# A change to a kernel

A Trainium2 kernel in Tile. Each change is traced through the code before it is run; then its result is given, and at the end why.

## The inputs

From the reference program:

~~~python
D_MODEL = 1024
BATCH = 1
SEQ = 512
DEPTH = 2
GRID_W = 64
CTX_LEN = 256
N_MIXERS = 4
GROUP_WIDTH = D_MODEL // N_MIXERS
HEAD_DIM = 64
A_HEADS = GROUP_WIDTH // HEAD_DIM
A_KV_HEADS = A_HEADS // 2
WINDOW = 128
BLK = 128
B_HEADS = GROUP_WIDTH // HEAD_DIM
B_QK_DIM = HEAD_DIM // 2
C_HEADS = GROUP_WIDTH // HEAD_DIM
RET_CHUNK = 128
D_HEADS = GROUP_WIDTH // HEAD_DIM
NA_ROWS = 8
NA_COLS = 16
NA_QCB = 16
NA_KCB = 2 * NA_QCB
D_FF = 4 * D_MODEL
ROPE_BASE = 10000.0
EPS = 1e-6
NEG_INF = -1e30
IN_WIDTHS = (A_HEADS * HEAD_DIM, A_KV_HEADS * HEAD_DIM, A_KV_HEADS * HEAD_DIM,
             2 * B_HEADS * B_QK_DIM, 2 * B_HEADS * B_QK_DIM, B_HEADS * HEAD_DIM,
             C_HEADS * HEAD_DIM, C_HEADS * HEAD_DIM, C_HEADS * HEAD_DIM, C_HEADS * HEAD_DIM,
             D_HEADS * HEAD_DIM, D_HEADS * HEAD_DIM, D_HEADS * HEAD_DIM)
IN_WIDTH = sum(IN_WIDTHS)
kernel_name = 'hybrid_parallel_heads_dit_block'
~~~

The reference program's inputs, by name, type and shape:

~~~text
x: float32 [1, 512, 1024]
c: float32 [1, 1024]
ctx: float32 [1, 256, 1024]
c_ctx: float32 [1024]
w_mod: float32 [2, 1024, 6144]
b_mod: float32 [2, 6144]
norm1_g: float32 [2, 1024]
norm2_g: float32 [2, 1024]
w_in: float32 [2, 1024, 3072]
w_out: float32 [2, 1024, 1024]
a_qnorm_g: float32 [2, 64]
a_knorm_g: float32 [2, 64]
a_sink: float32 [2, 4]
b_qnorm_g: float32 [2, 32]
b_knorm_g: float32 [2, 32]
b_lambda_q1: float32 [2, 32]
b_lambda_k1: float32 [2, 32]
b_lambda_q2: float32 [2, 32]
b_lambda_k2: float32 [2, 32]
b_subln_g: float32 [2, 64]
c_decay_fwd: float32 [2, 4]
c_decay_bwd: float32 [2, 4]
c_gn_g: float32 [2, 64]
d_qnorm_g: float32 [2, 64]
d_knorm_g: float32 [2, 64]
d_rpb: float32 [2, 4, 15, 31]
w_mlp1: float32 [2, 1024, 4096]
w_mlp2: float32 [2, 4096, 1024]
~~~

## The kernel

This version passes the check below. Parts that the changes do not touch are left out, as marked.

~~~python
import math
from contextlib import ExitStack
import numpy as np
import concourse.bass as bass
import concourse.tile as tile
from concourse import mybir
from concourse._compat import with_exitstack
F32 = mybir.dt.float32
F32R = mybir.dt.float32r
AF = mybir.ActivationFunctionType
OP = mybir.AluOpType
PSUM = bass.MemoryType.PSUM
D = 1024
NX = 512
NC_ = 256
NT = NX + NC_
DEPTH = 2
DFF = 4096
EPS = 1e-6
NEG = -1e30
KC = 8
SRC_COLS = {'a_q': 0, 'a_k': 256, 'a_v': 384, 'b_q': 512, 'b_k': 768, 'b_v': 1024,
# ... lines 23 to 25 left out
    def add(name, base, cols):
        t.append((name, [SRC_COLS[base] + c for c in cols]))
# ... lines 28 to 37 left out
TILES = in_tiles()
TIDX = {n: i for i, (n, _) in enumerate(TILES)}
COLS = ['n1'] * 8 + ['n2'] * 8 + ['bm'] * 48 + ['aq', 'ak', 'bq', 'bk', 'bs', 'cg', 'dq', 'dk']
CB = {'n1': 0, 'n2': 8, 'bm': 16}
for _i, _n in enumerate(COLS[64:]):
    CB[_n] = 64 + _i
NCOL = len(COLS)
PRE = ['ak', 'av', 'aq0', 'aq1']
LOADS = 'x0 x1 x2 x3 m0 x4 x5 x6 x7 w0 m1 m2 m3 w1 m4 m5 m6 m7'
AHEAD = 12
LAG = 1
TM = 3
LEAD0 = 0.25
LEAD1 = 0.35
MMB = 3
PTB = 2
PSB = 2
POB = 1
ZQ = 5
U3 = 17
MID = 14
WPRI = 15
PB = 7
PTS = 5
WR = 5
WB = 4
BOOST = 0
GRP = 3
CA = 38
CBB = 26
CC = 22
CD = 18
TAILC = 15e3
MODAT = [1, 2, 2, 2, 3, 3]
ORDER = ['a0 b0 b1 c0 c1 d0 d1'] * 2
def weave(units, ins, ats, cost_in, cost_at, tail, lead, boost, extra):
    n = len(units)
    ready = {}
    def fill_stream():
        for i, (x, u) in enumerate(units):
            g = ins[x](u)
            done = 0
            ex = extra(i)
            for c in ex:
                yield i
            try:
                while True:
                    done += next(g)
                    yield i + min(done / cost_in[x], 0.99)
            except StopIteration as e:
                ready[i] = e.value
            yield i + 1.0
        if tail is not None:
            done = 0
            for c in tail:
                done += c
                yield n + done / TAILC
        while True:
            yield 1e9
    fs = fill_stream()
    pos = 0.0
    for i, (x, u) in enumerate(units):
        while i not in ready:
            pos = next(fs)
        done = 0
        g = ats[x](u, *ready[i])
        while True:
            with boost():
                c = next(g, None)
            if c is None:
                break
            done += c
            goal = i + 1 + min(done / cost_at[x], 1.0) + lead
            while pos < goal:
                pos = next(fs)
    if tail is not None:
        for _ in tail:
            pass
@with_exitstack
def body(ctx: ExitStack, tc, A):
    nc = tc.nc
    V, S, G, T, SY = nc.vector, nc.scalar, nc.gpsimd, nc.tensor, nc.sync
    cons = ctx.enter_context(tc.tile_pool(name="cons", bufs=1))
    main = ctx.enter_context(tc.tile_pool(name="main", bufs=1))
    wp = ctx.enter_context(tc.tile_pool(name="wp", bufs=2))
    pp = ctx.enter_context(tc.tile_pool(name="pp", bufs=1, space=PSUM))
    dr = ctx.enter_context(tc.tile_pool(name="dr", bufs=1, space=bass.MemoryType.DRAM))
    cnt = [0]
    def nm(p):
        cnt[0] += 1
        return f"{p}{cnt[0]}"
    def psmm():
        return pp.tile([128, 512], F32, name=nm("mm"), tag="mm", bufs=MMB)
    def pst():
        return pp.tile([128, 512], F32, name=nm("pt"), tag="pt", bufs=PTB)
    def pso():
        return pp.tile([128, 512], F32, name=nm("po"), tag="po", bufs=POB)
    def pss():
        return pp.tile([128, 512], F32, name=nm("ps"), tag="ps", bufs=PSB)
    S.preload_act_table_set("natural_log_exp_and_others")
    ident = cons.tile([128, 128], F32, name="ident")
    SY.dma_start(out=ident, in_=A['ident'])
    gones = {}
    for G, w in ((1, D), (2, 64), (4, 32)):
        t = cons.tile([128, 128], F32, name=f"gones{G}")
        V.memset(t, 0.0)
        r = 128 // G
        for i in range(G):
            V.memset(t[r * i:r * i + r, r * i:r * i + r], 1.0 / w)
        gones[G] = t
    zcol = cons.tile([128, 1], F32, name="zcol")
    V.memset(zcol, 0.0)
    epsc = cons.tile([128, 1], F32, name="epsc")
    V.memset(epsc, EPS)
    colc = cons.tile([128, 2, NCOL], F32, name="colc")
    SY.dma_start(out=colc, in_=A['cols'])
    cc = cons.tile([128, 2, 8], F32, name="cc")
    SY.dma_start(out=cc, in_=A['cc'])
    rowb = cons.tile([128, 2, 12], F32, name="rowb")
    SY.dma_start(out=rowb, in_=A['rowb'][:, :, 0:12])
    ce = cons.tile([128, 2, 8], F32, name="ce")
    S.activation(ce, cc, AF.Exp, scale=-1.0)
    V.tensor_scalar(ce, ce, 1.0, None, op0=OP.add)
    V.reciprocal(ce, ce)
    sil = cons.tile([128, 8, 32], F32, name="sil")
    V.memset(sil, 0.0)
    V.tensor_tensor(sil[:, :, 0:2].rearrange("p k v -> p v k"), ce, cc, op=OP.mult)
    sel4 = cons.tile([128, 2], F32, name="sel4")
    for i in range(4):
        V.tensor_copy(sel4[32 * i:32 * i + 32], ident[32 * i:32 * i + 32, 32 * i:32 * i + 2])
    sel2 = cons.tile([128, 2, 2], F32, name="sel2")
    V.memset(sel2, 0.0)
    for v in range(2):
        V.memset(sel2[:, v, v:v + 1], 1.0)
    sel2r = cons.tile([128, 2, 2], F32R, name="sel2r")
    S.activation(sel2r, sel2, AF.Copy)
    def rstd(ps, sq, e3, n, G):
        for ap, s, l in ps:
            T.matmul(ap, lhsT=gones[G], rhs=sq[:, s:s + l], start=True, stop=True)
        rsqrt(ps, sq, e3, n)
    def rsqrt(ps, sq, e3, n):
        for ap, s, l in ps:
            S.activation(e3[:, s:s + l], ap, AF.Ln, bias=epsc)
        S.activation(e3[:, :n], e3[:, :n], AF.Exp, scale=-0.5)
        S.activation(sq[:, :n], e3[:, :n], AF.Square)
        for ap, s, l in ps:
            V.scalar_tensor_tensor(sq[:, s:s + l], ap, EPS, sq[:, s:s + l], op0=OP.add, op1=OP.mult)
        V.scalar_tensor_tensor(sq[:, :n], sq[:, :n], -3.0, e3[:, :n], op0=OP.add, op1=OP.mult)
    def split(src, hi, lo):
        S.activation(hi, src, AF.Copy)
        V.tensor_tensor(lo, src, hi.bitcast(F32), op=OP.subtract)
    def wload(src, k0=0, k1=8, dst=None):
        res = []
        for a in range(k0, k1, 4):
            n = min(4, k1 - a)
            r = wp.tile([128, 512], F32, name=nm("wr"), tag="wr", bufs=WR)[:, :128 * n]
            SY.dma_start(out=r, in_=src[:, 128 * a:128 * a + 128 * n])
            if dst is not None:
                hi, lo = dst
            else:
                hi = wp.tile([128, 512], F32R, name=nm("wh"), tag="wh", bufs=WB)
                lo = wp.tile([128, 512], F32R, name=nm("wl"), tag="wl", bufs=WB)
            with tc.high_priority(offset=WPRI):
                split(r, hi[:, :128 * n], lo[:, :128 * n])
            res += [(hi[:, 128 * k:128 * k + 128], lo[:, 128 * k:128 * k + 128]) for k in range(n)]
        return res
    xd = None
    def halves(n):
        r = [(0, 512)]
        if n > 512:
            r.append((512, n - 512))
        return r
    def drain(g):
        try:
            while True:
                next(g)
        except StopIteration as e:
            return e.value
    def gemm(w, act, parts):
        outs = [(psmm()[:, :l], s, l) for s, l in parts]
        for p, s, l in outs:
            for k, ((wh, wl), (ah, al)) in enumerate(zip(w, act)):
                T.matmul(p, lhsT=wh, rhs=ah[:, s:s + l], start=(k == 0), stop=False)
                T.matmul(p, lhsT=wh, rhs=al[:, s:s + l], start=False, stop=False)
                T.matmul(p, lhsT=wl, rhs=ah[:, s:s + l], start=False, stop=(k == len(act) - 1))
                if k % 2 == 1:
                    yield 6 * l * 0.43
        return outs
    def u3(p):
        return main.tile([128, 768], F32, name=nm(p), tag="u3", bufs=U3)
    def u3r(p):
        return main.tile([128, 768], F32R, name=nm(p), tag="u3", bufs=U3)
    def zq():
        return main.tile([128, 768], F32, name=nm("zq"), tag="zq", bufs=ZQ)
    def zm():
        return main.tile([128, 768], F32, name=nm("zm"), tag="zm", bufs=2)
    def mod_add(L, modc, p2, cs, n):
        V.tensor_tensor(modc[:, cs, :], p2[:, 0:2 * n].rearrange("p (j v) -> p j v", v=2),
                        colc[:, L, 16:64][:, cs].unsqueeze(2).to_broadcast([128, n, 2]), op=OP.add)
    def mod_mm(p, k, w):
        j = 32 * (k % 4)
        T.matmul(p[j:j + 32], lhsT=sil[:, k, :], rhs=w, start=(k < 4), stop=(k >= 4))
    def mod_cols(L, modc, p, p2, cs, n):
        row = zm()[:, 0:128 * n]
        S.activation(row, p, AF.Copy)
        for j in range(n):
            T.matmul(p2[:, 2 * j:2 * j + 2], lhsT=row[:, 128 * j:128 * j + 128], rhs=sel4, start=True, stop=True)
        mod_add(L, modc, p2, cs, n)
    def mods_first_load(pool, nb):
        res = []
        for a, l in ((0, 768), (768, 768), (1536, 512)):
            r = u3("w0") if nb % 2 else pool.tile([128, 768], F32, name=nm("w0"), tag="P", bufs=PB)
            SY.dma_start(out=r[:, :l], in_=A['wmod0'][nb, :, a:a + l])
            res += [r[:, c:c + 256] for c in range(0, l, 256)]
        return res
    def mods_first(modc, nb, w):
        p = pst()
        for k in range(8):
            mod_mm(p[:, 0:256], k, w[k])
        mod_cols(0, modc, p[:, 0:256], p[:, 256:260], slice(nb, nb + 9, 8), 2)
    def mods_pe(L, modc, blocks):
        for nb in blocks:
            p = psmm()
            for k in range(8):
                r = wp.tile([128, 512], F32, name=nm("wr"), tag="wr", bufs=WR)
                SY.dma_start(out=r, in_=A['wmod'][L, nb, k // 2][:, 512 * (k % 2):512 * (k % 2) + 512])
                mod_mm(p, k, r)
                yield 215
            mod_cols(L, modc, p, pst(), slice(4 * nb, 4 * nb + 4), 4)
            yield 200
    def mods_dve(L, modc, blocks, pool):
        for nb in blocks:
            acc = pool.tile([128, 2, 512], F32, name=nm("acc"), tag="acc", bufs=1)
            for kk in range(4):
                for j in range(2):
                    r = pool.tile([128, 512], F32, name=nm("wm"), tag="wm", bufs=2)
                    SY.dma_start(out=r, in_=A['wmod'][L, nb, kk, :, 512 * j:512 * j + 512])
                    k = 2 * kk + j
                    for v in range(2):
                        if k == 0:
                            V.tensor_scalar(acc[:, v], r, sil[:, k, v:v + 1], None, op0=OP.mult)
                        else:
                            V.scalar_tensor_tensor(acc[:, v], r, sil[:, k, v:v + 1], acc[:, v], op0=OP.mult, op1=OP.add)
                if kk < 3:
                    yield 0
            p = pst()
            for v in range(2):
                parts = [main.tile([128, 768], F32R, name=nm("az"), tag="zq", bufs=ZQ)[:, 0:512] for _ in range(2)]
                split(acc[:, v], *parts)
                for i, a in enumerate(parts):
                    T.matmul(p[0:2, :], lhsT=sel2r[:, v, :], rhs=a, start=(v == i == 0), stop=(v == i == 1))
            row = zm()[0:2, 0:512]
            S.activation(row, p[0:2, :], AF.Copy)
            p2 = pst()
            for j in range(4):
                T.transpose(p2[:, 2 * j:2 * j + 2], row[:, 128 * j:128 * j + 128], ident[0:2, 0:2])
            mod_add(L, modc, p2, slice(4 * nb, 4 * nb + 4), 4)
            yield 0
    def sqacc(acc, x, s, l, first):
        c = slice(s, s + l)
        if first:
            S.activation(acc[:, c], x[:, c], AF.Square)
        else:
            sq = zq()
            S.activation(sq[:, :l], x[:, c], AF.Square)
            V.tensor_tensor(acc[:, c], acc[:, c], sq[:, :l], op=OP.add)
    def nacc():
        return u3("nacc")
    def gains(gs, modc, base, gcol, k, n):
        V.tensor_scalar(gs[:, k:k + n], modc[:, base + 8 + k:base + 8 + k + n, :], 1.0, -0.5, op0=OP.add, op1=OP.mult)
        V.tensor_tensor(gs[:, k:k + n], gs[:, k:k + n], gcol[:, k:k + n].unsqueeze(2).to_broadcast([128, n, 2]), op=OP.mult)
    def norm_stat(acc, s, l):
        y = zm()
        rstd([(pss()[:, :l], 0, l)], acc[:, s:s + l], y, l, 1)
        return acc[:, s:s + l]
    def norm_chunk(h, k, x, y, gs, modc, base, s, l, v):
        c = slice(s, s + l)
        sh = modc[:, base + k, v:v + 1]
        u = zq()
        V.scalar_tensor_tensor(u[:, :l], x[:, c], gs[:, k, v:v + 1], y, op0=OP.mult, op1=OP.mult)
        S.activation(h[k][0][:, c], u[:, :l], AF.Identity, bias=sh)
        V.scalar_tensor_tensor(h[k][1][:, c], u[:, :l], sh, h[k][0][:, c].bitcast(F32), op0=OP.add, op1=OP.subtract)
    def norm_group(h, xts, y, gs, modc, base, s, l, v):
        for k in range(KC):
            norm_chunk(h, k, xts[k], y, gs, modc, base, s, l, v)
            yield
    def htile(p):
        return main.tile([128, 770], F32R, name=nm(p), tag="h", bufs=16)
    def htiles():
        return [(htile("hh"), htile("hl")) for _ in range(KC)]
    def gstile():
        return cons.tile([128, 8, 2], F32, name=nm("gs"), tag="gs", bufs=2)
    def mods_mlp(pool):
        yield from mods_dve(0, modcs[0], (10, 11), pool)
        yield from mods_dve(1, modcs[1], range(12), pool)
    LATCTX = [(0, 512, 0), (512, 256, 1)]
    modcs = [cons.tile([128, 48, 2], F32, name=f"modc{L}") for L in range(DEPTH)]
    for L in range(DEPTH):
        last = L == DEPTH - 1
        nq = NX if last else NT
# ... lines 338 to 340 left out
        modc = modcs[L]
        att = ExitStack()
        ap_ = att.enter_context(tc.tile_pool(name=f"att{L}", bufs=1))
        if L == 0:
            xts = [None] * 8
            xsrc = A['xT']
            w0, pw, pre = {}, {}, {}
            ms = [pss()[:, :l] for _, l, _ in LATCTX]
            def load(what, i):
                if what == 'x':
                    xts[i] = u3("x")
                    SY.dma_start(out=xts[i], in_=A['xT'][:, i, :])
                    sq = zq()
                    S.activation(sq, xts[i], AF.Square)
                    for p, (s, l, _) in zip(ms, LATCTX):
                        T.matmul(p, lhsT=gones[1], rhs=sq[:, s:s + l], start=(i == 0), stop=(i == 7))
                elif what == 'm':
                    w0[i] = mods_first_load(ap_, i)
                else:
                    for j, n in enumerate(PRE):
                        dst = None
                        if i == 1 and j % 2 == 0:
                            t = ap_.tile([128, 1024], F32R, name=nm("wg"), tag="grp", bufs=GRP)
                            dst = t[:, 0:512], t[:, 512:1024]
                        elif i == 1:
                            dst = [ap_.tile([128, 512], F32R, name=nm("wg"), tag="PT", bufs=PTS) for _ in range(2)]
                        pw[n] = pw.get(n, []) + wload(A['win'][0, TIDX[n]], 4 * i, 4 * i + 4, dst)
            def pre_gemm(k, names):
                ah, al = h[k]
                for n in names:
                    wh, wl = pw[n][k]
                    for p, s, l in pre[n]:
                        T.matmul(p, lhsT=wh, rhs=ah[:, s:s + l], start=(k == 0 and s == 0), stop=False)
                        T.matmul(p, lhsT=wh, rhs=al[:, s:s + l], start=False, stop=False)
                        T.matmul(p, lhsT=wl, rhs=ah[:, s:s + l], start=False, stop=(k == 7 and (s == 0 or n in PRE[1::2])))
            order = [(c[0], int(c[1])) for c in LOADS.split()]
            for c in order[:AHEAD]:
                load(*c)
# ... lines 379 to 381 left out
            y = nacc()
            rsqrt([(p, s, l) for p, (s, l, _) in zip(ms, LATCTX)], y, zm(), NT)
            z, zr = zm(), main.tile([128, 768], F32R, name=nm("zr"), tag="zm", bufs=2)
            V.memset(z[:, 0:512], 0.0)
            S.activation(zr[:, 0:512], z[:, 0:512], AF.Copy)
            for i, n in enumerate(PRE):
                if i % 2 == 0:
# ... lines 389 to 408 left out
        def col(n):
            return cl[:, CB[n]:CB[n] + 1]
        gsc = cons.tile([128, 8], F32, name=nm("gsc"), tag="gsc", bufs=2)
        GI = {}
# ... lines 413 to 418 left out
        SY.dma_start(out=lv[:, 0:128], in_=A['rowb'][:, L, 12:140])
        ls = cons.tile([128, 3], F32, name=nm("ls"), tag="ls", bufs=2)
# ... lines 421 to 425 left out
        nlam = cons.tile([128, 1], F32, name=nm("nlam"), tag="nlam", bufs=2)
        V.tensor_scalar(nlam, ls[:, 2:3], -1.0, None, op0=OP.mult)
        lg = cons.tile([128, 8], F32, name=nm("lg"), tag="lg", bufs=2)
        lsg_emit(nc, cons, nm, rb[:, 4:12], lg)
        nlg = cons.tile([128, 8], F32, name=nm("nlg"), tag="nlg", bufs=2)
        V.tensor_scalar(nlg, lg, -1.0, None, op0=OP.mult)
        of = [None] * 8
        def oft(c):
            of[c] = u3("of")
            return of[c]
        def inproj(name, n):
            if name in pre:
                return pre.pop(name)
            return (yield from gemm(wload(A['win'][L, TIDX[name]]), h, halves(n)))
        def perm(ap):
            return ap[:, 0:512].rearrange("p (b r c) -> p r b c", b=4, r=8, c=16)
        def nat(ap):
            return ap.rearrange("p (r b c) -> p r b c", b=4, r=8, c=16)
        HALF = (slice(0, 64), slice(64, 128))
        def qstack(t, n):
            st = (u3r("qs"), u3r("qs"))
            for h, x in enumerate(st):
                a, b = HALF[h], HALF[1 - h]
                S.activation(x[a, :n], t[a, :n], AF.Copy)
                V.tensor_tensor(x[b, :n], t[a, :n], x[a, :n].bitcast(F32), op=OP.subtract)
            return st
        def kstack(t, n):
            st, lo = (u3r("ks"), u3r("ks")), u3r("kl")
            for h, x in enumerate(st):
                a, b = HALF[h], HALF[1 - h]
                S.activation(x[a, :n], t[a, :n], AF.Copy)
                SY.dma_start(out=x[b, :n].bitcast(F32), in_=x[a, :n].bitcast(F32))
                V.tensor_tensor(lo[a, :n], t[a, :n], x[a, :n].bitcast(F32), op=OP.subtract)
            return st, lo
        def parts(t, n):
            hi, lo = u3r("qh"), u3r("ql")
            split(t[:, :n], hi[:, :n], lo[:, :n])
            return hi, lo
        def ropetab(kind):
            t = ap_.tile([128, 2, 512], F32, name=nm("rt"), tag="grp", bufs=GRP)
            SY.dma_start(out=t, in_=A['rope' + kind])
            return t
        def qk(out, name, n, G, tab=None, gc=None, mask=None, permute=False):
            ps = yield from inproj(name, n)
            sq, t = zq(), zq()
            for p, s, l in ps:
                if permute and s == 0:
                    S.activation(perm(sq), nat(p), AF.Square)
                else:
                    S.activation(sq[:, s:s + l], p, AF.Square)
            for p, s, l in ps:
                if tab is not None and s == 0:
                    S.activation(t[:, 0:512], p, AF.Copy, scale=gc)
                    sh = zq()
                    V.stream_shuffle(sh[:, 0:512], t[:, 0:512], mask)
                    V.tensor_tensor(t[:, 0:512], t[:, 0:512], tab[:, 0], op=OP.mult)
                    V.tensor_tensor(sh[:, 0:512], sh[:, 0:512], tab[:, 1], op=OP.mult)
                    V.tensor_tensor(t[:, 0:512], t[:, 0:512], sh[:, 0:512], op=OP.add)
                elif permute and s == 0:
                    S.activation(perm(t), nat(p), AF.Copy, scale=gc)
                else:
                    S.activation(t[:, s:s + l], p, AF.Copy, scale=gc)
            yield 0
            rstd(ps, sq, zq(), n, G)
            yield n * 1.7
            V.tensor_tensor(t[:, :n], t[:, :n], sq[:, :n], op=OP.mult)
            r = out(t, n)
            yield 0
            return r
        def vt(name, permute=False):
            ps = yield from inproj(name, NT)
            raw = zq()
            for p, s, l in ps:
                if permute and s == 0:
                    S.activation(perm(raw), nat(p), AF.Copy)
                else:
                    S.activation(raw[:, s:s + l], p, AF.Copy)
            vv = ap_.tile([128, 2, 6, 128], F32R, name=nm("vv"), tag="v", bufs=2)
            for s, l in halves(NT):
                p = pst()
                j0, nj = s // 128, l // 128
                for j in range(nj):
                    T.transpose(p[:, 128 * j:128 * j + 128], raw[:, s + 128 * j:s + 128 * j + 128], ident)
                pv = p[:, :l].rearrange("p (j h c) -> p h j c", h=2, c=64)
                split(pv, vv[:, :, j0:j0 + nj, 0:64], vv[:, :, j0:j0 + nj, 64:128])
                yield l
            return vv
        def qkmm(o, q, k, h, qs, ks, keys_first):
            (kd, kl), a = k, HALF[h]
            for i, (x, y) in enumerate(((q[h][:, qs], kd[h][:, ks]), (q[h][a, qs], kl[a, ks]))):
                if keys_first:
                    x, y = y, x
                T.matmul(o, lhsT=x, rhs=y, start=(i == 0), stop=(i == 1))
        def pvmm(po, c0, l, vv, hh, t, ph, pl, start, stop):
            if stop:
                T.matmul(po[0:64, c0:c0 + l], lhsT=vv[:, hh, t, 0:64], rhs=pl, start=False, stop=False)
            T.matmul(po[:, c0:c0 + l], lhsT=vv[:, hh, t], rhs=ph, start=start, stop=stop)
            if not stop:
                T.matmul(po[0:64, c0:c0 + l], lhsT=vv[:, hh, t, 0:64], rhs=pl, start=False, stop=False)
        def evac_t(po, l):
            ev = ap_.tile([64, 512], F32, name=nm("ev"), tag="PT", bufs=PTS)
            S.activation(ev[:, :l], po[64:128, :l], AF.Copy)
            return ev
        def ptile():
            return ap_.tile([128, 768], F32, name=nm("P"), tag="P", bufs=PB)
        def smalls():
            return cons.tile([128, 16], F32, name=nm("sm"), tag="sm", bufs=8)
        def ptt():
            return (ap_.tile([128, 512], F32R, name=nm("pth"), tag="PT", bufs=PTS),
                    ap_.tile([128, 512], F32R, name=nm("ptl"), tag="PT", bufs=PTS))
        def rowmax(dst, src, init, acc):
            V.tensor_tensor_reduce(dst, src, zcol.to_broadcast([128, src.shape[-1]]), 1.0, init, OP.add, OP.max, acc)
        def band_pair(items, sinks):
# ... lines 539 to 545 left out
            for i, (n, q, k, h, mask) in enumerate(items):
                win = [] if n >= 4 else [t for t in (n - 1, n, n + 1) if 0 <= t < 4]
                w = 128 * len(win)
                P = ptile()
# ... lines 550 to 571 left out
        nblk = 4 if last else 6
# ... lines 573 to 575 left out
        def grptile():
            return ap_.tile([128, 1024], F32, name=nm("gp"), tag="grp", bufs=GRP)
        def in_a(_):
            tab = ropetab('A')
            k = yield from qk(kstack, 'ak', NT, 2, tab, GI['ak'], m16)
            v = yield from vt('av')
            q = []
            for r in range(2):
                q.append((yield from qk(qstack, f'aq{r}', nq, 2, tab, GI['aq'], m16)))
            return q, k, v
# ... lines 586 to 617 left out
        def headnorm(raw, n):
            sq = zm()
            S.activation(sq[:, :n], raw[:, :n], AF.Square)
            rstd([(pss()[:, :l], s, l) for s, l in halves(n)], sq, zm(), n, 2)
            return sq
        def in_b(u):
            if u == 0:
                tabs['b'] = ropetab('B')
            tab = tabs['b']
            k = yield from qk(parts, f'bk{u}', NT, 4, tab, GI['bk'], m8)
            v = yield from vt(f'bv{u}')
            q = yield from qk(parts, f'bq{u}', nq, 4, tab, GI['bq'], m8)
            return q, k, v
        def at_b(u, q, k, v):
            vv = v
            raw = oft(2 + u)
            for hh in range(2):
                st = []
# ... lines 636 to 644 left out
                for n2 in range(nblk // 2):
# ... lines 646 to 648 left out
                    for n in (2 * n2, 2 * n2 + 1):
# ... lines 650 to 655 left out
                        for j in range(2):
                            P = ptile()
# ... lines 658 to 665 left out
                        for j in range(2):
                            S.activation(Pj[j][:, :nk], Pj[j][:, :nk], AF.Exp, bias=sm[:, 6 + j:7 + j], accum_out=sm[:, 4 + j:5 + j])
                        V.reciprocal(sm[:, 8:10], sm[:, 4:6])
                        V.tensor_scalar(sm[:, 10:11], sm[:, 9:10], nlam, None, op0=OP.mult)
                        S.activation(Pj[0][:, :nk], Pj[0][:, :nk], AF.Copy, scale=sm[:, 8:9])
                        V.scalar_tensor_tensor(Pj[0][:, :nk], Pj[1][:, :nk], sm[:, 10:11], Pj[0][:, :nk], op0=OP.mult, op1=OP.add)
                        Ps.append(Pj[0])
                        yield 330
                    po = pso()
# ... lines 675 to 688 left out
                    ev = evac_t(po, 256)
                    V.tensor_tensor(raw[rows, 256 * n2:256 * n2 + 256], po[0:64, 0:256], ev[:, 0:256], op=OP.add)
            sq = headnorm(raw, nq)
            V.scalar_tensor_tensor(raw[:, :nq], raw[:, :nq], GI['bs'], sq[:, :nq], op0=OP.mult, op1=OP.mult)
        def cqk(out, name, n, sc):
            ps = yield from inproj(name, n)
            t = zq()
            for p, s, l in ps:
                S.activation(t[:, s:s + l], p, AF.Copy, scale=sc)
            return out(t, n)
        def ctables(hd):
            lf, nlb = lg[:, hd:hd + 1], nlg[:, 4 + hd:5 + hd]
            tb = grptile()
            tx = ap_.tile([128, 2, 512], F32, name=nm("tx"), tag="grp", bufs=GRP)
# ... lines 703 to 737 left out
        def at_c(u, q, k, v, gt, nxt):
            vv = v
            raw = oft(4 + u)
            for hh in range(2):
# ... lines 742 to 746 left out
                for part in range(1 if last else 2):
# ... lines 748 to 751 left out
                    for i, t in enumerate(kts):
# ... lines 753 to 760 left out
                        P = ptile()
# ... lines 762 to 766 left out
                    ev = evac_t(po, l)
                    V.tensor_tensor(raw[rows, qs], po[0:64, :l], ev[:, :l], op=OP.add)
            V.tensor_tensor(gt[:, :nq], gt[:, :nq], raw[:, :nq], op=OP.mult)
            sq = headnorm(raw, nq)
            V.tensor_tensor(raw[:, :nq], gt[:, :nq], sq[:, :nq], op=OP.mult)
        def in_d(u):
            k = yield from qk(kstack, f'dk{u}', NT, 2, None, GI['dk'], None, True)
            v = yield from vt(f'dv{u}', True)
            q = yield from qk(qstack, f'dq{u}', nq, 2, None, GI['dq'], None, True)
            return q, k, v
# ... lines 777 to 826 left out
        xnew = [None] * 8
        def out_ac():
            osp = []
            for c in range(6):
                hi, lo = htile("oh"), htile("ol")
                split(of[c][:, :nq], hi[:, :nq], lo[:, :nq])
                osp.append((hi, lo))
            for m in range(8):
                xr = u3("xr")
                SY.dma_start(out=xr[:, :nq], in_=xsrc[:, m, :nq])
                ps = yield from gemm(wload(A['wout'][L, m], 0, 6), osp, halves(nq))
                xnew[m] = u3("x")
                for p, s, l in ps:
                    V.scalar_tensor_tensor(xnew[m][:, s:s + l], p, modc[:, 16 + m, s // 512:s // 512 + 1], xr[:, s:s + l],
                                           op0=OP.mult, op1=OP.add)
                yield 0
        units = [(x[0], int(x[1])) for x in ORDER[L].split()]
        ins = {'a': in_a, 'b': in_b, 'c': in_c, 'd': in_d}
        ats = {'a': at_a, 'b': at_b, 'c': at_c, 'd': at_d}
        per = (7800 if not last else 5200)
        cost_in = {'a': 4.2 * per, 'b': 3.2 * per, 'c': 4.1 * per, 'd': 3.2 * per}
        cost_at = {x: c * (.82 if last else 1) for x, c in {'a': CA * 1e3, 'b': CBB * 1e3, 'c': CC * 1e3, 'd': CD * 1e3}.items()}
        weave(units, ins, ats, cost_in, cost_at, out_ac(), [LEAD0, LEAD1][L], lambda: tc.high_priority(offset=BOOST),
              lambda i: mods_pe(0, modc, [4 + j for j in range(6) if MODAT[j] == i]) if L == 0 else ())
        att.close()
        mlp = ExitStack()
        mp = mlp.enter_context(tc.tile_pool(name=f"mlp{L}", bufs=1))
        def midt(p):
            return mp.tile([128, 768], F32R, name=nm(p), tag="mid", bufs=MID)
# ... lines 856 to 860 left out
        xts = xnew
# ... lines 862 to 865 left out
        ms = [pss()[:, :l] for _, l, _ in parts]
        for m in range(8):
            ps = drain(gemm(wload(A['wout'][L, m], 6, 8), osp, halves(nq)))
            hi, lo = htile("hh"), htile("hl")
            h2.append((hi, lo))
            sq = zq()
            for (p, _, _), mp_, (s, l, v) in zip(ps, ms, parts):
# ... lines 873 to 875 left out
                V.scalar_tensor_tensor(lo[:, s:s + l], xx, gs2[:, m, v:v + 1], hi[:, s:s + l].bitcast(F32), op0=OP.mult, op1=OP.subtract)
                S.activation(sq[:, s:s + l], xx, AF.Square)
                T.matmul(mp_, lhsT=gones[1], rhs=sq[:, s:s + l], start=(m == 0), stop=(m == 7))
            split(modc[:, 24 + m, :], hi[:, nq:nq + 2], lo[:, nq:nq + 2])
        y2 = nacc()
        rsqrt([(p, s, l) for p, (s, l, _) in zip(ms, parts)], y2, zm(), nq)
        if not last:
            xd = dr.tile([128, 8, 768], F32, name="xd")
        md = mods_mlp(mp) if L == 0 else iter(())
        pend = iter(())
        for Q in range(4):
            mid = []
            for f in range(8):
# ... lines 889 to 891 left out
                b1 = cons.tile([128, 2], F32, name=nm("b1"), tag="b1", bufs=4)
# ... lines 893 to 935 left out
def lsg_emit(nc, pool, nm, src, dst):
    V, S = nc.vector, nc.scalar
    n = src.shape[-1]
    def t(p):
        return pool.tile([128, n], F32, name=nm(p), tag="lsg", bufs=8)
    e, s, q, r = t("le"), t("ls"), t("lq"), t("lr")
    V.tensor_scalar(s, src, -1.0, None, op0=OP.mult)
    V.tensor_tensor(s, s, src, op=OP.min)
    S.activation(e, s, AF.Exp)
    V.tensor_scalar(s, e, 2.0, None, op0=OP.add)
    V.reciprocal(s, s)
    V.tensor_tensor(s, s, e, op=OP.mult)
    V.tensor_tensor(q, s, s, op=OP.mult)
# ... lines 949 to 951 left out
        V.tensor_tensor(r, r, q, op=OP.mult)
        V.tensor_scalar(r, r, 2.0 / (2 * i + 1), None, op0=OP.add)
    V.tensor_tensor(r, r, s, op=OP.mult)
    V.tensor_scalar(s, src, 0.0, None, op0=OP.min)
    V.tensor_tensor(dst, s, r, op=OP.subtract)
def _consts():
# ... lines 958 to 961 left out
    def rope(dh, reps):
# ... lines 963 to 973 left out
        return np.ascontiguousarray(np.stack([np.tile(cos, (reps, 1)), np.tile(sin, (reps, 1))], 1))
# ... lines 975 to 986 left out
def _dbias_index():
    bad = 15 * 31
    qr, qc = np.arange(128) // 16, np.arange(128) % 16
    def blk(n, t):
        kr, kc = np.arange(128) // 16, np.arange(128) % 16 + 16 * t
        qcol = qc + 16 * n
        cs = np.clip(qcol - 8, 0, 48)
        dr = kr[None, :] - qr[:, None] + 7
        dc = np.clip(kc[None, :] - qcol[:, None] + 15, 0, 30)
        ok = (kc[None, :] >= cs[:, None]) & (kc[None, :] < cs[:, None] + 16)
        return np.where(ok, dr * 31 + dc, bad)
    return np.concatenate([blk(0, 0), blk(0, 1), blk(1, 0), blk(1, 1), blk(1, 2), blk(3, 2), blk(3, 3)], 1)
def _pack(inp):
# ... lines 1000 to 1016 left out
    w1 = g['w_mlp1'].reshape(DEPTH, 8, 128, 32, 128).transpose(0, 3, 2, 1, 4)
    a['w1'] = np.ascontiguousarray(w1).reshape(DEPTH, 32, 128, 1024)
    w2 = g['w_mlp2'].reshape(DEPTH, 4, 8, 128, 8, 128).transpose(0, 1, 4, 3, 2, 5)
    a['w2'] = np.ascontiguousarray(w2).reshape(DEPTH, 4, 8, 128, 1024)
    wm = g['w_mod'].reshape(DEPTH, 4, 2, 128, 12, 512).transpose(0, 4, 1, 3, 2, 5)
    a['wmod'] = np.ascontiguousarray(wm).reshape(DEPTH, 12, 4, 128, 1024)
    w0 = g['w_mod'][0, :, :2048].reshape(8, 128, 8, 256).transpose(2, 1, 0, 3)
    w0 = w0.reshape(2, 4, 128, 8, 2, 128).transpose(1, 4, 2, 3, 0, 5)
    a['wmod0'] = np.ascontiguousarray(w0).reshape(8, 128, 2048)
    cols = np.zeros((128, DEPTH, NCOL), f)
    for l in range(DEPTH):
# ... lines 1028 to 1030 left out
        for n, src, d in (('aq', 'a_qnorm_g', 64), ('ak', 'a_knorm_g', 64), ('bq', 'b_qnorm_g', 32), ('bk', 'b_knorm_g', 32)):
            v = g[src][l]
            cols[:, l, CB[n]] = np.tile(v, 128 // d)
        for n, src in (('bs', 'b_subln_g'), ('cg', 'c_gn_g'), ('dq', 'd_qnorm_g'), ('dk', 'd_knorm_g')):
            cols[:, l, CB[n]] = np.tile(g[src][l], 2)
# ... lines 1036 to 1044 left out
def kernel(**inputs):
# ... lines 1046 to 1048 left out
    arrays, A = {}, {}
    for n, a in _pack(inputs).items():
        a = np.ascontiguousarray(a)
        arrays[f"in_{n}_dram"] = a
        A[n] = nc.dram_tensor(f"in_{n}_dram", a.shape, mybir.dt.from_np(a.dtype), kind="ExternalInput").ap()
    A['out'] = nc.dram_tensor("out_0_dram", (128, 8, NX), F32, kind="ExternalOutput").ap()
# ... lines 1055 to 1060 left out
~~~

## The check

Each version is built for the chip and then run in the instruction-level simulator with its race detector on. The run must end, and the outputs must be finite and agree with the reference within bounds. A version can fail by a data race, a semaphore race, a deadlock, NaN or inf, wrong values, a read of memory that it has not written, or a refusal by the build. The simulator fills memory that was never written with NaN and refuses most reads of bytes that still belong to an earlier tile. Tile gives a tile its slot at its first write; tiles of one tag take their slots in the order in which the code first writes them, while other ready work may be reordered; a deadlock over slots is found when the kernel is built. The race detector takes semaphore waits and drains, with what follows from them, as order. Queue order serves between TensorE's matmuls and transposes, except in the row-tile case below; on another engine it does not order a compute instruction's write after an earlier compute instruction's read, whatever the distance. It also counts as data races, when nothing orders them, two engines on one PSUM bank and 32-partition quadrant, reads included; two matmuls from different row tiles of one tiling mode into one bank and quadrant; and two Pool instructions in which different Q7 cores both read or both write the same 16 partitions, the cores being counted from each operand's start partition. A wait on an engine's compute instruction covers its earlier compute instructions. Most reads of SBUF or PSUM bytes last written under another tensor's name are refused, padding included.

## Change 1, to the kernel above

~~~diff
--- before.py
+++ after.py
@@ -42,13 +42,14 @@
 for _i, _n in enumerate(COLS[64:]):
     CB[_n] = 64 + _i
 NCOL = len(COLS)
-PRE = ['ak', 'av', 'aq0', 'aq1']
-LOADS = 'x0 x1 x2 x3 m0 x4 x5 x6 x7 w0 m1 m2 m3 w1 m4 m5 m6 m7'
+PRE = ['ak', 'av']
+LOADS = 'x0 x1 x2 x3 x4 x5 x6 x7 m0 w0 m1 m2 m3 w1 m4 m5 m6 m7'
 AHEAD = 12
 LAG = 1
-TM = 3
-LEAD0 = 0.25
-LEAD1 = 0.35
+TM = 1
+RT = 'pt'
+LEAD0 = 0.35
+LEAD1 = 0.5
 MMB = 3
 PTB = 2
 PSB = 2
@@ -56,30 +57,31 @@
 ZQ = 5
 U3 = 17
 MID = 14
-WPRI = 15
+WPRI = 30
 PB = 7
 PTS = 5
 WR = 5
 WB = 4
 BOOST = 0
 GRP = 3
-CA = 38
-CBB = 26
-CC = 22
-CD = 18
-TAILC = 15e3
-MODAT = [1, 2, 2, 2, 3, 3]
+CA0 = 38
+CB0 = 24
+CC0 = 18
+CD0 = 16
+CA1 = 34
+CB1 = 20
+CC1 = 18
+CD1 = 11
+TAILC = 1e4
+MP = 8
 ORDER = ['a0 b0 b1 c0 c1 d0 d1'] * 2
-def weave(units, ins, ats, cost_in, cost_at, tail, lead, boost, extra):
+def weave(units, ins, ats, cost_in, cost_at, tail, lead, boost):
     n = len(units)
     ready = {}
     def fill_stream():
         for i, (x, u) in enumerate(units):
             g = ins[x](u)
             done = 0
-            ex = extra(i)
-            for c in ex:
-                yield i
             try:
                 while True:
                     done += next(g)
@@ -137,14 +139,23 @@
     S.preload_act_table_set("natural_log_exp_and_others")
     ident = cons.tile([128, 128], F32, name="ident")
     SY.dma_start(out=ident, in_=A['ident'])
-    gones = {}
-    for G, w in ((1, D), (2, 64), (4, 32)):
-        t = cons.tile([128, 128], F32, name=f"gones{G}")
+    gones = cons.tile([128, 128], F32, name="gones")
+    V.memset(gones, 1.0 / D)
+    gmean = {}
+    for w in (64, 32):
+        t = cons.tile([128, 32], F32, name=f"gmean{w}")
         V.memset(t, 0.0)
-        r = 128 // G
-        for i in range(G):
-            V.memset(t[r * i:r * i + r, r * i:r * i + r], 1.0 / w)
-        gones[G] = t
+        for g in range(128 // w):
+            V.memset(t[w * g:w * g + w, w // 32 * g:w // 32 * g + w // 32], 1.0 / w)
+        gmean[w] = t
+    spread = cons.tile([128, 3, 128], F32R, name="spread")
+    with tc.tile_pool(name="sp0", bufs=1) as sp0:
+        t = sp0.tile([128, 3, 128], F32, name="spread0")
+        V.memset(t, 0.0)
+        for j in range(3):
+            V.tensor_copy(t[32 * j:32 * j + 32, j].rearrange("p (g c) -> p g c", c=32),
+                          ident[32 * j:32 * j + 32, 32 * j:32 * j + 4].unsqueeze(2).to_broadcast([32, 4, 32]))
+        S.activation(spread, t, AF.Copy)
     zcol = cons.tile([128, 1], F32, name="zcol")
     V.memset(zcol, 0.0)
     epsc = cons.tile([128, 1], F32, name="epsc")
@@ -159,9 +170,10 @@
     S.activation(ce, cc, AF.Exp, scale=-1.0)
     V.tensor_scalar(ce, ce, 1.0, None, op0=OP.add)
     V.reciprocal(ce, ce)
-    sil = cons.tile([128, 8, 32], F32, name="sil")
-    V.memset(sil, 0.0)
-    V.tensor_tensor(sil[:, :, 0:2].rearrange("p k v -> p v k"), ce, cc, op=OP.mult)
+    silp = cons.tile([128, 48], F32, name="silp")
+    V.memset(silp, 0.0)
+    sil = silp[:, 0:16].rearrange("p (k v) -> p k v", v=2)
+    V.tensor_tensor(sil.rearrange("p k v -> p v k"), ce, cc, op=OP.mult)
     sel4 = cons.tile([128, 2], F32, name="sel4")
     for i in range(4):
         V.tensor_copy(sel4[32 * i:32 * i + 32], ident[32 * i:32 * i + 32, 32 * i:32 * i + 2])
@@ -171,17 +183,30 @@
         V.memset(sel2[:, v, v:v + 1], 1.0)
     sel2r = cons.tile([128, 2, 2], F32R, name="sel2r")
     S.activation(sel2r, sel2, AF.Copy)
-    def rstd(ps, sq, e3, n, G):
+    def rstd(ps, sq, n, w, rr, add=None):
+        nb = n // 256
+        pm = ps[-1][0][0:32 * nb, 0:256]
+        for j in range(nb):
+            pj = pm[32 * j:32 * j + 32]
+            T.matmul(pj, lhsT=gmean[w], rhs=sq[:, 256 * j:256 * j + 256], start=True, stop=add is None)
+            for i in range(0 if add is None else 2):
+                T.matmul(pj[:, 128 * i:128 * i + 128], lhsT=add[:, 8 * j + 4 * i:8 * j + 4 * i + 32], rhs=ident, start=False, stop=(i == 1))
+        q, e3 = sq[0:32 * nb, 0:256], sq[0:32 * nb, 256:512]
+        rsqrt([(pm, 0, 256)], q, e3, 256, add is None)
+        rr = rr[0:32 * nb]
+        split(q, rr[:, 0:256], rr[:, 256:512])
+        for j in range(nb):
+            p, s, _ = ps[j // 2]
+            c = 256 * j - s
+            for i in range(2):
+                T.matmul(p[:, c:c + 256], lhsT=spread[0:32 * nb, j], rhs=rr[:, 256 * i:256 * i + 256], start=(i == 0), stop=(i == 1))
+    def rsqrt(ps, sq, e3, n, eps=True):
         for ap, s, l in ps:
-            T.matmul(ap, lhsT=gones[G], rhs=sq[:, s:s + l], start=True, stop=True)
-        rsqrt(ps, sq, e3, n)
-    def rsqrt(ps, sq, e3, n):
-        for ap, s, l in ps:
-            S.activation(e3[:, s:s + l], ap, AF.Ln, bias=epsc)
+            S.activation(e3[:, s:s + l], ap, AF.Ln, bias=(epsc if eps else zcol)[0:ap.shape[0]])
         S.activation(e3[:, :n], e3[:, :n], AF.Exp, scale=-0.5)
         S.activation(sq[:, :n], e3[:, :n], AF.Square)
         for ap, s, l in ps:
-            V.scalar_tensor_tensor(sq[:, s:s + l], ap, EPS, sq[:, s:s + l], op0=OP.add, op1=OP.mult)
+            V.scalar_tensor_tensor(sq[:, s:s + l], ap, EPS if eps else 0.0, sq[:, s:s + l], op0=OP.add, op1=OP.mult)
         V.scalar_tensor_tensor(sq[:, :n], sq[:, :n], -3.0, e3[:, :n], op0=OP.add, op1=OP.mult)
     def split(src, hi, lo):
         S.activation(hi, src, AF.Copy)
@@ -236,7 +261,7 @@
                         colc[:, L, 16:64][:, cs].unsqueeze(2).to_broadcast([128, n, 2]), op=OP.add)
     def mod_mm(p, k, w):
         j = 32 * (k % 4)
-        T.matmul(p[j:j + 32], lhsT=sil[:, k, :], rhs=w, start=(k < 4), stop=(k >= 4))
+        T.matmul(p[j:j + 32], lhsT=silp[:, 2 * k:2 * k + 32], rhs=w, start=(k < 4), stop=(k >= 4))
     def mod_cols(L, modc, p, p2, cs, n):
         row = zm()[:, 0:128 * n]
         S.activation(row, p, AF.Copy)
@@ -255,16 +280,19 @@
         for k in range(8):
             mod_mm(p[:, 0:256], k, w[k])
         mod_cols(0, modc, p[:, 0:256], p[:, 256:260], slice(nb, nb + 9, 8), 2)
-    def mods_pe(L, modc, blocks):
-        for nb in blocks:
+    def mods_pe(modc):
+        for hb in range(12):
+            r = []
+            for kk in range(4):
+                r.append(wp.tile([128, 512], F32, name=nm("wr"), tag="wr", bufs=WR))
+                SY.dma_start(out=r[kk], in_=A['wmodh'][hb, kk])
             p = psmm()
             for k in range(8):
-                r = wp.tile([128, 512], F32, name=nm("wr"), tag="wr", bufs=WR)
-                SY.dma_start(out=r, in_=A['wmod'][L, nb, k // 2][:, 512 * (k % 2):512 * (k % 2) + 512])
-                mod_mm(p, k, r)
-                yield 215
-            mod_cols(L, modc, p, pst(), slice(4 * nb, 4 * nb + 4), 4)
-            yield 200
+                mod_mm(p[:, 0:256], k, r[k // 2][:, 256 * (k % 2):256 * (k % 2) + 256])
+            mod_cols(0, modc, p[:, 0:256], p[:, 256:260], slice(16 + 2 * hb, 18 + 2 * hb), 2)
+            yield
+        while True:
+            yield
     def mods_dve(L, modc, blocks, pool):
         for nb in blocks:
             acc = pool.tile([128, 2, 512], F32, name=nm("acc"), tag="acc", bufs=1)
@@ -308,7 +336,9 @@
         V.tensor_tensor(gs[:, k:k + n], gs[:, k:k + n], gcol[:, k:k + n].unsqueeze(2).to_broadcast([128, n, 2]), op=OP.mult)
     def norm_stat(acc, s, l):
         y = zm()
-        rstd([(pss()[:, :l], 0, l)], acc[:, s:s + l], y, l, 1)
+        p = pss()[:, :l]
+        T.matmul(p, lhsT=gones, rhs=acc[:, s:s + l], start=True, stop=True)
+        rsqrt([(p, 0, l)], acc[:, s:s + l], y, l)
         return acc[:, s:s + l]
     def norm_chunk(h, k, x, y, gs, modc, base, s, l, v):
         c = slice(s, s + l)
@@ -345,15 +375,12 @@
             xts = [None] * 8
             xsrc = A['xT']
             w0, pw, pre = {}, {}, {}
-            ms = [pss()[:, :l] for _, l, _ in LATCTX]
+            acc1 = nacc()
             def load(what, i):
                 if what == 'x':
                     xts[i] = u3("x")
                     SY.dma_start(out=xts[i], in_=A['xT'][:, i, :])
-                    sq = zq()
-                    S.activation(sq, xts[i], AF.Square)
-                    for p, (s, l, _) in zip(ms, LATCTX):
-                        T.matmul(p, lhsT=gones[1], rhs=sq[:, s:s + l], start=(i == 0), stop=(i == 7))
+                    sqacc(acc1, xts[i], 0, NT, i == 0)
                 elif what == 'm':
                     w0[i] = mods_first_load(ap_, i)
                 else:
@@ -372,15 +399,16 @@
                     for p, s, l in pre[n]:
                         T.matmul(p, lhsT=wh, rhs=ah[:, s:s + l], start=(k == 0 and s == 0), stop=False)
                         T.matmul(p, lhsT=wh, rhs=al[:, s:s + l], start=False, stop=False)
-                        T.matmul(p, lhsT=wl, rhs=ah[:, s:s + l], start=False, stop=(k == 7 and (s == 0 or n in PRE[1::2])))
+                        T.matmul(p, lhsT=wl, rhs=ah[:, s:s + l], start=False, stop=(k == 7 and (s == 0 or n in PRE[1::2] + PRE[-1:])))
             order = [(c[0], int(c[1])) for c in LOADS.split()]
             for c in order[:AHEAD]:
                 load(*c)
             order = order[AHEAD:]
             h = htiles()
             gs = gstile()
-            y = nacc()
-            rsqrt([(p, s, l) for p, (s, l, _) in zip(ms, LATCTX)], y, zm(), NT)
+            y = acc1
+            for s, l, _ in LATCTX:
+                norm_stat(acc1, s, l)
             z, zr = zm(), main.tile([128, 768], F32R, name=nm("zr"), tag="zm", bufs=2)
             V.memset(z[:, 0:512], 0.0)
             S.activation(zr[:, 0:512], z[:, 0:512], AF.Copy)
@@ -430,10 +458,13 @@
         nlg = cons.tile([128, 8], F32, name=nm("nlg"), tag="nlg", bufs=2)
         V.tensor_scalar(nlg, lg, -1.0, None, op0=OP.mult)
         of = [None] * 8
+        modp = mods_pe(modc)
         def oft(c):
             of[c] = u3("of")
             return of[c]
         def inproj(name, n):
+            for _ in range(L == 0 and MP <= TIDX[name] < MP + 12):
+                next(modp)
             if name in pre:
                 return pre.pop(name)
             return (yield from gemm(wload(A['win'][L, TIDX[name]]), h, halves(n)))
@@ -486,9 +517,12 @@
                 else:
                     S.activation(t[:, s:s + l], p, AF.Copy, scale=gc)
             yield 0
-            rstd(ps, sq, zq(), n, G)
-            yield n * 1.7
-            V.tensor_tensor(t[:, :n], t[:, :n], sq[:, :n], op=OP.mult)
+            if RT != 'mm':
+                ps = [((pst() if RT == 'pt' else pss())[:, :l], s, l) for s, l in halves(n)]
+            rstd(ps, sq, n, 128 // G, main.tile([128, 768], F32R, name=nm("rr"), tag="zq", bufs=ZQ))
+            yield n * 1.3
+            for p, s, l in ps:
+                V.tensor_tensor(t[:, s:s + l], t[:, s:s + l], p, op=OP.mult)
             r = out(t, n)
             yield 0
             return r
@@ -615,11 +649,12 @@
                         c = 256 * g + 128 * r
                         V.tensor_tensor(o[r][64 * g:64 * g + 64, 128 * n:128 * n + 128], po[0:64, c:c + 128],
                                         ev[:, c:c + 128], op=OP.add)
-        def headnorm(raw, n):
+        def headnorm(raw, n, add=None):
             sq = zm()
             S.activation(sq[:, :n], raw[:, :n], AF.Square)
-            rstd([(pss()[:, :l], s, l) for s, l in halves(n)], sq, zm(), n, 2)
-            return sq
+            ps = [(pss()[:, :l], s, l) for s, l in halves(n)]
+            rstd(ps, sq, n, 64, main.tile([128, 768], F32R, name=nm("rr"), tag="zm", bufs=2), add)
+            return ps
         def in_b(u):
             if u == 0:
                 tabs['b'] = ropetab('B')
@@ -631,6 +666,7 @@
         def at_b(u, q, k, v):
             vv = v
             raw = oft(2 + u)
+            l0 = cons.tile([128, 6, 2], F32, name=nm("l0"), tag="l0", bufs=2)
             for hh in range(2):
                 st = []
                 for j in range(2):
@@ -664,10 +700,10 @@
                         V.tensor_scalar(sm[:, 6:8], sm[:, 2:4] if lo_k == 0 else sm[:, 0:2], -1.0, None, op0=OP.mult)
                         yield 330
                         for j in range(2):
-                            S.activation(Pj[j][:, :nk], Pj[j][:, :nk], AF.Exp, bias=sm[:, 6 + j:7 + j], accum_out=sm[:, 4 + j:5 + j])
-                        V.reciprocal(sm[:, 8:10], sm[:, 4:6])
-                        V.tensor_scalar(sm[:, 10:11], sm[:, 9:10], nlam, None, op0=OP.mult)
-                        S.activation(Pj[0][:, :nk], Pj[0][:, :nk], AF.Copy, scale=sm[:, 8:9])
+                            S.activation(Pj[j][:, :nk], Pj[j][:, :nk], AF.Exp, bias=sm[:, 6 + j:7 + j],
+                                         accum_out=sm[:, 4:5] if j else l0[:, n, hh:hh + 1])
+                        V.reciprocal(sm[:, 9:10], sm[:, 4:5])
+                        V.tensor_scalar(sm[:, 10:11], sm[:, 9:10], nlam, l0[:, n, hh:hh + 1], op0=OP.mult, op1=OP.mult)
                         V.scalar_tensor_tensor(Pj[0][:, :nk], Pj[1][:, :nk], sm[:, 10:11], Pj[0][:, :nk], op0=OP.mult, op1=OP.add)
                         Ps.append(Pj[0])
                         yield 330
@@ -688,8 +724,12 @@
                         yield 1080
                     ev = evac_t(po, 256)
                     V.tensor_tensor(raw[rows, 256 * n2:256 * n2 + 256], po[0:64, 0:256], ev[:, 0:256], op=OP.add)
-            sq = headnorm(raw, nq)
-            V.scalar_tensor_tensor(raw[:, :nq], raw[:, :nq], GI['bs'], sq[:, :nq], op0=OP.mult, op1=OP.mult)
+            lsq = cons.tile([128, 56], F32, name=nm("lsq"), tag="lsq", bufs=1)
+            V.memset(lsq, EPS)
+            S.activation(lsq[:, 0:4 * nblk].rearrange("p (n h c) -> p n h c", h=2, c=2),
+                         l0[:, 0:nblk].unsqueeze(3).to_broadcast([128, nblk, 2, 2]), AF.Square, scale=EPS ** 0.5)
+            for p, s, l in headnorm(raw, nq, lsq):
+                V.scalar_tensor_tensor(raw[:, s:s + l], raw[:, s:s + l], GI['bs'], p, op0=OP.mult, op1=OP.mult)
         def cqk(out, name, n, sc):
             ps = yield from inproj(name, n)
             t = zq()
@@ -767,8 +807,8 @@
                     ev = evac_t(po, l)
                     V.tensor_tensor(raw[rows, qs], po[0:64, :l], ev[:, :l], op=OP.add)
             V.tensor_tensor(gt[:, :nq], gt[:, :nq], raw[:, :nq], op=OP.mult)
-            sq = headnorm(raw, nq)
-            V.tensor_tensor(raw[:, :nq], gt[:, :nq], sq[:, :nq], op=OP.mult)
+            for p, s, l in headnorm(raw, nq):
+                V.tensor_tensor(raw[:, s:s + l], gt[:, s:s + l], p, op=OP.mult)
         def in_d(u):
             k = yield from qk(kstack, f'dk{u}', NT, 2, None, GI['dk'], None, True)
             v = yield from vt(f'dv{u}', True)
@@ -845,9 +885,8 @@
         ats = {'a': at_a, 'b': at_b, 'c': at_c, 'd': at_d}
         per = (7800 if not last else 5200)
         cost_in = {'a': 4.2 * per, 'b': 3.2 * per, 'c': 4.1 * per, 'd': 3.2 * per}
-        cost_at = {x: c * (.82 if last else 1) for x, c in {'a': CA * 1e3, 'b': CBB * 1e3, 'c': CC * 1e3, 'd': CD * 1e3}.items()}
-        weave(units, ins, ats, cost_in, cost_at, out_ac(), [LEAD0, LEAD1][L], lambda: tc.high_priority(offset=BOOST),
-              lambda i: mods_pe(0, modc, [4 + j for j in range(6) if MODAT[j] == i]) if L == 0 else ())
+        cost_at = {x: c * 1e3 for x, c in zip('abcd', [[CA0, CB0, CC0, CD0], [CA1, CB1, CC1, CD1]][L])}
+        weave(units, ins, ats, cost_in, cost_at, out_ac(), [LEAD0, LEAD1][L], lambda: tc.high_priority(offset=BOOST))
         att.close()
         mlp = ExitStack()
         mp = mlp.enter_context(tc.tile_pool(name=f"mlp{L}", bufs=1))
@@ -875,7 +914,7 @@
                 S.activation(hi[:, s:s + l], xx, AF.Copy, scale=gs2[:, m, v:v + 1])
                 V.scalar_tensor_tensor(lo[:, s:s + l], xx, gs2[:, m, v:v + 1], hi[:, s:s + l].bitcast(F32), op0=OP.mult, op1=OP.subtract)
                 S.activation(sq[:, s:s + l], xx, AF.Square)
-                T.matmul(mp_, lhsT=gones[1], rhs=sq[:, s:s + l], start=(m == 0), stop=(m == 7))
+                T.matmul(mp_, lhsT=gones, rhs=sq[:, s:s + l], start=(m == 0), stop=(m == 7))
             split(modc[:, 24 + m, :], hi[:, nq:nq + 2], lo[:, nq:nq + 2])
         y2 = nacc()
         rsqrt([(p, s, l) for p, (s, l, _) in zip(ms, parts)], y2, zm(), nq)
@@ -1020,6 +1059,8 @@
     a['w2'] = np.ascontiguousarray(w2).reshape(DEPTH, 4, 8, 128, 1024)
     wm = g['w_mod'].reshape(DEPTH, 4, 2, 128, 12, 512).transpose(0, 4, 1, 3, 2, 5)
     a['wmod'] = np.ascontiguousarray(wm).reshape(DEPTH, 12, 4, 128, 1024)
+    wh = g['w_mod'][0, :, 2048:5120].reshape(4, 2, 128, 12, 256).transpose(3, 0, 2, 1, 4)
+    a['wmodh'] = np.ascontiguousarray(wh).reshape(12, 4, 128, 512)
     w0 = g['w_mod'][0, :, :2048].reshape(8, 128, 8, 256).transpose(2, 1, 0, 3)
     w0 = w0.reshape(2, 4, 128, 8, 2, 128).transpose(1, 4, 2, 3, 0, 5)
     a['wmod0'] = np.ascontiguousarray(w0).reshape(8, 128, 2048)
~~~

### Trace

**Step 1. Inventory of the diff.**
- Constants: `PRE` shrinks to two names, `LOADS` is reordered, `TM`, leads, `WPRI`, costs and `TAILC` change; `RT='pt'` and `MP=8` are new.
- `weave`: the `extra` argument goes.
- `gones` becomes one tile; `gmean` [128,32] ×2, `spread` [128,3,128] F32R and a short pool `sp0` are new.
- `sil` becomes a view of `silp` [128,48].
- `rstd`: compact statistic on 32·nb rows, rsqrt there, then a spread matmul back to 128 rows; `rsqrt` gains `eps`.
- `mod_mm` and `mods_pe`: overlapping lhsT windows, half blocks from `wmodh`, called from `inproj`.
- `norm_stat`, layer 0 load: `sqacc` into `acc1` instead of matmuls into `ms`.
- `qk`: two `pt` tiles carry the statistic; `rr` on tag `zq`.
- `headnorm`: returns PSUM; `rr` on tag `zm`.
- `at_b`: softmax is left unnormalised by l0, with EPS·l0² added to the statistic.
- `_pack`: new `wmodh`.

**Step 2. Compact statistic.** For n=768, nb=3 and `pm = ps[-1][0][0:96, 0:256]`; for n=512, nb=2 and 64 rows. Each `pj` is one quadrant and `lhsT=gmean[w]` is [128,32], so M=32 lands at partitions 0, 32, 64. Group means: w=64 gives columns 0:2 and 2:4; w=32 gives columns 0..3. Rows 4 to 31 hold zero. Is log of zero reached? `bias=epsc` makes it Ln(1e-6); the result is about -2000, finite, so the later product with zero is zero.

**Step 3. Overwriting `sq` while it is still an input.** `q` and `e3` are columns 0:256 and 256:512 of `sq`, rows 0:96. The first write, Ln into `e3`, reads `pm`, and all nb matmuls that read `sq` have to finish for that. Tile adds the waits for each quadrant and column range it sees. Column 512 is the upper edge for n=512 and exists in the 768-wide tile.

**Step 4. Spread.** Copy j puts `ident[32j:32j+32, 32j:32j+4]`, each column repeated 32 times, into rows 32j..; thus row 32j+m is one on columns 32m..32m+31. `lhsT=spread[0:32*nb, j]` is K=96 or 64 from partition 0, rhs is `rr[:,0:256]` then `rr[:,256:512]`, both F32R. Outputs: j=0 to ps[0] column 0, j=1 column 256, j=2 to ps[1] column 0. Does the start of j=1 spoil j=0? The Trainium skill's PSUM page says `first_mm` clears the bits of the bank and no data; j=0's two matmuls are already issued and TensorE matmuls complete in program order, so the data stands. `pm` shares a bank with the spread output, but its last readers feed `rr`, so the overwrite follows by data.

**Step 5. The `add` path.** `lsq` is 56 wide; the largest window is 8·2+4+32=52. `add` is transposed by `ident`: row m, column c gets `add[c, 8j+4i+m]`. The layout `(n h c)` with n=2j+i puts head h at rows 2h, 2h+1, matching gmean's pairs. `start=False` after a start over all 256 columns means both 128-column halves accumulate. Unused rows hold other squares or EPS, all positive, so `zcol` as Ln bias is safe. The memset covers all 56 columns before the Square writes 4·nblk.

**Step 6. Mathematics in `at_b`.** P0 stays exp, P1 is scaled by nlam·l0/l1. The result is l0 times the old one. The norm then needs mean + EPS·l0², and `scale=EPS ** 0.5` under Square gives exactly that. `l0[:, n, hh]` is written for n below nblk and both heads before `l0[:, 0:nblk]` is read. Two pointer scalars in `tensor_scalar` are both F32. The old normaliser's -2 factor is unchanged, so `GI['bs']` still fits.

**Step 7. Slot questions.** In `qk`, two `pt` tiles fill `PTB=2` and survive `yield n * 1.3`. Can attention's next `pst` tile block their release? Release needs only the later `V.tensor_tensor` on `t` and `p`; their inputs were all emitted before the yield, and none needs a slot given out afterwards. Ready work may pass the blocked matmul. `rr` replaces the old `zq()` one for one, and in `headnorm` `rr` replaces the old `zm()`; neither grows a tag. `headnorm` has no yield before its consumers, so two `ps` banks suffice. Which bank `pre` uses for `ak` and `av` is in lines 389 to 408, left out; it held four names before and holds two now.

**Step 8. Modulation.** `silp[:, 2*k:2*k+32]` ends at 46 for k=7. Rows 0 and 1 of each quadrant are chunk k; rows 2 onward are finite extras that `sel4` multiplies by zero. `mods_pe`: k=0 takes r[0] columns 0:256, k=3 r[1] columns 256:512, k=7 r[3] columns 256:512, matching `transpose(3, 0, 2, 1, 4)`. Block hb=0 fills chunks 16..17, hb=11 fills 38..39; `mods_mlp` has 40..47. Four `wr` tiles fit in five slots. `p[:, 256:260]` shares the bank with p, but its matmul reads `row`, copied from p first.

**Step 9. Do all twelve blocks run?** The input width of 3072 makes 24 tiles; indices 8 to 19 each call `next(modp)` once when `inproj` sees them. The order in `in_tiles` and body of `in_c` are left out; the tiles need only be projected before `out_ac`, which fill_stream starts after every unit. `range(False)` and `range(True)` are legal.

**Step 10. Layer 0 statistics.** `acc1` sums eight squares; first trip i=0 writes all 768 columns, later ones add through `zq`. `norm_stat` on (0,512) and (512,256) leaves the result in `acc1`, where `y` previously lived, one `u3` slot as before. The stop set `PRE[1::2] + PRE[-1:]` is `['av','av']`, still the last name in the shared context bank.

**Step 11. Space.** Printed tiles before: main 123008, wp 26624, layer pool 56320, constants about 5840, near 211800 before padding, of about 212,800 bytes. Growth: gones, gmean, spread +768; sil −832; l0 +96; lsq +224; net about +256 before padding. `sp0` is closed before the layer pool opens. This stays an uncertain margin, with no printed line exceeding it.

**Step 12. Weighing.** No fault follows from the printed lines. Riskiest is the two `pt` banks held over a yield; `V.tensor_tensor(t[:, s:s + l], t[:, s:s + l], p, op=OP.mult)` closes it, needing nothing emitted later. The tight SBUF sum and the hidden bank choice for `pre` are the remaining doubts. The forecast is a pass.

Verdict before the run: it passes the check (chance of passing: 75 in 100).

### Result

The version passed the check.

## Why change 1 passed

A near version produced NaN or inf:

~~~text
NonfiniteError: dt.float32@ps582_2724_set:[[512, 96], [1, 256]]_acted has 13824 nonfinite elements, 56.25%
~~~

From that version to this one:

~~~diff
--- before.py
+++ after.py
@@ -726,5 +726,5 @@
                     V.tensor_tensor(raw[rows, 256 * n2:256 * n2 + 256], po[0:64, 0:256], ev[:, 0:256], op=OP.add)
             lsq = cons.tile([128, 56], F32, name=nm("lsq"), tag="lsq", bufs=1)
-            V.memset(lsq, 0.0)
+            V.memset(lsq, EPS)
             S.activation(lsq[:, 0:4 * nblk].rearrange("p (n h c) -> p n h c", h=2, c=2),
                          l0[:, 0:nblk].unsqueeze(3).to_broadcast([128, nblk, 2, 2]), AF.Square, scale=EPS ** 0.5)
~~~

The easiest place to break is the compact statistic in `at_b`. Each head's mean fills only a few rows of a 32-row block, yet `rsqrt` takes the log of all rows. With `add` given, `rsqrt(..., add is None)` selects `zcol`, so no epsilon protects an unused row.

By the code, row m of block j, half i, receives `lsq` column 8j+4i+m on top of the `gmean` product, which is zero for rows 4 to 31. The Square fills columns 0 to 23 when `nblk` is 6; the memset alone sets columns 24 to 55. `V.memset(lsq, EPS)` makes those rows EPS, and Ln is finite.

With 0.0, rows with 8j+4i+m of 24 or more are zero: 8, 12, 16, 20, 24 and 28 rows over the six halves, 108 in all. Times 128 columns gives 13824, the count in the message, of 96·256 = 24576, or 56.25%. The printed pattern has 96 partitions and 256 columns, which is `pm` in layer 0. The deciding rule is log of zero; the code fixes which rows hold zero, and the message confirms it. The other calls of `rstd` pass no `add` and keep the bias `epsc`.

The trace in hindsight. The forecast was right. Step 5 decided it: "Unused rows hold other squares or EPS, all positive, so `zcol` as Ln bias is safe", together with its window end of 52 inside the 56 columns the memset covers. Step 12 named the two `pt` banks as riskiest; the near version's run points at step 5's place instead. Steps 7, 9 and 10 rested in part on left-out lines: the bank choice for `pre`, `in_tiles` and `in_c`. The pass settles for the simulator the doubts about the SBUF total, the `pt` slots and the `pre` banks. The chip run is not run.

To carry over. When a statistic is packed into part of a 32-row block and its epsilon moves from the Ln bias into an added operand, check that every padding row of that operand's windows is positive, for each block and half.
